# A change to a kernel

A Trainium2 kernel in Tile for eight cores. Each change is traced through the code before it is run; then its result is given, and at the end why.

## The inputs

From the reference program:

~~~python
D_MODEL = 1024
BATCH = 1
SEQ = 1024
DEPTH = 1
N_MIXERS = 3
CHUNK = 64
Q_BLOCK = 128
RMS_EPS = 1e-6
LN_EPS = 1e-5
CONV_WIDTH = D_MODEL
CONV_K = 31
FOX_HEAD_DIM = 64
FOX_HEADS = D_MODEL // FOX_HEAD_DIM
FOX_WIDTH = FOX_HEADS * FOX_HEAD_DIM
SSM_WIDTH = D_MODEL
SSM_GROUP = 16
SSM_GROUPS = SSM_WIDTH // SSM_GROUP
SSM_STATE = 64
DT_MIN = 1e-3
DT_MAX = 1e-1
N_CONV_LAYERS = len(range(0, DEPTH, N_MIXERS))
N_FOX_LAYERS = len(range(1, DEPTH, N_MIXERS))
N_SSM_LAYERS = len(range(2, DEPTH, N_MIXERS))
kernel_name = "interleaved_conv_fox_s5_trunk"
~~~

## The kernel

This version passes the check below.

~~~python
from contextlib import ExitStack
import numpy as np
import ml_dtypes
import concourse.bass as bass
from concourse import mybir
from concourse.libnrt import PhysicalAddress, logical_to_physical_core_id, get_dma_mask_from_physical
BF = mybir.dt.bfloat16
F32 = mybir.dt.float32
ACTF = mybir.ActivationFunctionType
ALU = mybir.AluOpType
ET = mybir.EngineType
GROUP = [list(range(8))]
AXES = ("core_a", "core_b", "hbm")
D = 1024
KT = 8
TAPS = 31
PIECES = ((0,), (1,), (2, 3), (4, 5), (6, 7))
ND = 5
NT = 4 * TAPS
RMS_EPS = 1e-6
LN_EPS = 1e-5
def input_shard_spec():
    return {
        "a_conv_w": (None, None, AXES),
        "a_conv_b": (None, AXES),
    }
def const_table():
    ident = np.eye(128, dtype=np.float32)
    sel = np.zeros((128, 2, 8 * ND), np.float32)
    for g in range(4):
        for tap in range(TAPS):
            for half in range(2):
                j = 30 - tap + g + 4 * half
                if j < 8 * ND:
                    sel[g * TAPS + tap, half, j] = 0.5
    chan = np.zeros((128, 16), np.float32)
    chan[np.arange(128), np.arange(128) % 16] = 1.0
    grp = np.zeros((128, 4), np.float32)
    for g in range(4):
        grp[g * TAPS:(g + 1) * TAPS, g] = 1.0
    return np.concatenate([ident, sel.reshape(128, -1), chan, grp], axis=1).astype(ml_dtypes.bfloat16)
def peers(arm):
    node = arm.node_id_4
    me = arm.logical % 8
    base = arm.logical - me
    src = logical_to_physical_core_id(arm.logical, node)
    res = []
    for r in range(8):
        d = logical_to_physical_core_id(base + r, node)
        res.append((PhysicalAddress.from_phys(d, node_id=node), get_dma_mask_from_physical(src, d)))
    return me, res
def near_far(res):
    near = [r for r in range(1, 8) if res[r][1] == 0xffff]
    return near, [r for r in range(1, 8) if r not in near]
def runs(ranks):
    spans = []
    for r in ranks:
        if spans and spans[-1][1] == r:
            spans[-1][1] = r + 1
        else:
            spans.append([r, r + 1])
    return spans
def kernel(tc, ins, outs):
    nc = tc.nc
    out = outs[0][0].rearrange("(s h) k -> s h k", h=8)
    x = ins["x"][0]
    w_in = ins["a_w_in"][0].rearrange("(kt k) n -> k kt n", k=128)
    w_out = ins["a_w_out"][0].rearrange("(b p h) n -> h p b n", b=4, h=2)
    PSUM = bass.MemoryType.PSUM
    ctab = nc.inline_tensor(const_table(), name="ctab")
    V, S, P, T = nc.vector, nc.scalar, nc.gpsimd, nc.tensor
    sync = nc.sync
    with ExitStack() as stack:
        p = stack.enter_context(tc.tile_pool(name="s", bufs=1))
        pm = stack.enter_context(tc.tile_pool(name="pm", bufs=6, space=PSUM))
        pgate = stack.enter_context(tc.tile_pool(name="pgate", bufs=2, space=PSUM))
        stack.enter_context(tc.manual_schedule(engines={ET.PE, ET.Activation, ET.DVE, ET.SP, ET.Pool}))
        def bank(name, shape, dt=F32):
            return pm.tile(shape, dt, tag="m", name=name)
        def sb(name, shape, dt=BF):
            return p.tile(shape, dt, name=name)
        pid = P.partition_id()
        xo = sb("xo", [128, D])
        wab = sb("wab", [128, KT, 2, 128])
        wg = sb("wg", [128, KT, D])
        wo = sb("wo", [128, 8, D])
        xres = sb("xres", [128, D])
        ct = sb("ct", [128, 128 + 16 * ND + 16 + 4])
        par = sb("par", [8, 128])
        cw = sb("cw", [128, 128])
        rows = sb("rows", [1, 2, D])
        lnb = sb("lnb", [1, D])
        lng = sb("lng", [128, D])
        lngp = sb("lngp", [128, 2, 8, 64])
        for arm in tc.SwitchCoreId([ET.SP], n=128):
            me = arm.logical % 8
            sync.dma_start(out=xo[:, 0:512], in_=x[me * 128:me * 128 + 128, 0:512])
            sync.dma_start(out=xo[:, 512:1024], in_=x[me * 128:me * 128 + 128, 512:1024])
            sync.dma_start(out=ct[:], in_=ctab[:, :])
            sync.dma_start(out=par[:], in_=ins["norm_g"][0].rearrange("(r c) -> r c", r=8))
            sync.dma_start(out=wab[:, :, 0, :], in_=w_in[:, :, me * 128:me * 128 + 128])
            sync.dma_start(out=wab[:, :, 1, :], in_=w_in[:, :, D + me * 128:D + me * 128 + 128])
        for g in range(4):
            P.dma_start(out=cw[g * TAPS:(g + 1) * TAPS, :], in_=ins["a_conv_w"][0])
        sync.dma_start(out=rows[0:1, 0, 0:128], in_=ins["a_conv_b"][0:1, :])
        sync.dma_start(out=lnb[:], in_=ins["a_ln_b"][0:1, :])
        S.preload_act_table_set("silu_and_others")
        ident = ct[:, 0:128]
        sel = ct[:, 128:128 + 16 * ND].rearrange("p (h j) -> p h j", h=2)
        chan = ct[:, 128 + 16 * ND:144 + 16 * ND]
        hn = [sb(f"hn{i}", [128, 8, 16, len(q), 8]) for i, q in enumerate(PIECES)]
        recv = [sb(f"recv{h}", [128, 8, 64]) for h in range(2)]
        G = sb("G", [128, 8, D])
        cc = stack.enter_context(tc.collective(replica_groups=GROUP, shared_outs=[t[:] for t in hn + recv + [G]], sems=15))
        ones = sb("ones", [1, 128])
        V.memset(ones[:], 1.0)
        mhalf = sb("mhalf", [128, 1], F32)
        V.memset(mhalf[:], -0.5)
        uT = [sb(f"uT{h}", [128, 4, 132]) for h in range(2)]
        for h in range(2):
            V.memset(uT[h][:, :, 0:4], 0.0)
        grp = sb("grp", [128, 4], F32)
        ss = sb("ss", [128, 2], F32)
        sq = sb("sq", [128, D])
        S.activation(out=sq[:, 0:512], in_=xo[:, 0:512], func=ACTF.Square, scale=D ** -0.5, accum_out=ss[:, 0:1])
        V.scalar_tensor_tensor(out=sq[:, 512:], in0=xo[:, 512:], scalar=1.0 / D, in1=xo[:, 512:], op0=ALU.mult, op1=ALU.mult,
                               accum_out=ss[:, 1:2])
        V.tensor_copy(grp[:], ct[:, 144 + 16 * ND:])
        rs = sb("rs", [128, 1], F32)
        V.tensor_scalar(out=rs[:], in0=ss[:, 0:1], scalar1=ss[:, 1:2], scalar2=RMS_EPS, op0=ALU.add, op1=ALU.add)
        rr = sb("rr", [128, 1], F32)
        P.tensor_tensor(out=rr[:], in0=rs[:], in1=mhalf[:], op=ALU.pow)
        warm = pgate.tile([128, 4, 128], F32, tag="g", name="warm")
        def warm_up(n):
            for _ in range(n):
                T.matmul(warm[:, 0, :], lhsT=ident, rhs=ident, start=True, stop=True)
        parT = pgate.tile([128, 8], BF, tag="g", name="parT")
        warm_up(8)
        T.transpose(parT[:], par[:], ident[0:8, 0:8])
        prm = sb("prm", [128, 8], F32)
        V.tensor_copy(prm[:], parT[:])
        dg = sb("dg", [128, 128])
        V.tensor_scalar(out=dg[:], in0=ident, scalar1=rr[:], scalar2=None, op0=ALU.mult)
        bd = sb("bd", [128, KT, 4, 16])
        def block_diag(g):
            V.tensor_scalar(out=bd[0:NT, :, g, :], in0=cw[0:NT, :].rearrange("p (c m) -> p m c", m=8),
                            scalar1=grp[0:NT, g:g + 1], scalar2=None, op0=ALU.mult)
        for g in range(3):
            block_diag(g)
        warm_up(4)
        hno = [sb(f"hno{i}", [128, 16, len(q), 8]) for i, q in enumerate(PIECES)]
        xT = [bank(f"xT{i}", [128, len(q), 128]) for i, q in enumerate(PIECES)]
        for i, q in enumerate(PIECES):
            for t, kt in enumerate(q):
                T.matmul(xT[i][:, t, :], lhsT=xo[:, kt * 128:(kt + 1) * 128], rhs=dg[:], start=True, stop=True)
        for i, q in enumerate(PIECES):
            for t, kt in enumerate(q):
                src = xT[i][:, t, :].rearrange("k (s h) -> k s h", h=8)
                g = prm[:, kt:kt + 1]
                if i % 2 == 0:
                    S.activation(out=hno[i][:, :, t, :], in_=src, func=ACTF.Copy, scale=g)
                else:
                    V.tensor_scalar(out=hno[i][:, :, t, :], in0=src, scalar1=g, scalar2=None, op0=ALU.mult)
        for i in range(len(PIECES)):
            inc = cc.remote_dma_broadcast_einops(
                hn[i][:].rearrange("k r s t h -> k r (s t h)"), hno[i][:].rearrange("k s t h -> k (s t h)"),
                remote_sem=cc.sems[i], repeat="R P F -> S P R F")
            cc.wait_inc(cc.sems[i], inc, acquire=[hn[i][:]])
        block_diag(3)
        for t in (wg[:, 0, 0:1], wo[:, 0, 0:1], wo[:, 4, 0:1], xres[:, 0:1], lng[:, 0:1]):
            V.tensor_copy(t, hno[3][:, 0, 1, 0:1])
        warm_up(14)
        tps = pgate.tile([128, KT, 8 * ND], F32, tag="g", name="tps")
        for b in range(KT):
            for half in range(2):
                T.matmul(tps[64 * half:64 * half + 64, b, :], lhsT=bd[0:NT, b].rearrange("p g c -> p (g c)"),
                         rhs=sel[0:NT, half, :], start=True, stop=True)
        toep = sb("toep", [128, KT * ND, 8])
        V.tensor_copy(toep[:].rearrange("p a b -> p (a b)"), tps[:].rearrange("p a b -> p (a b)"))
        for i in range(8):
            sync.dma_start(out=wg[:, i, :], in_=w_in[:, i, 2 * D:3 * D])
        for arm in tc.SwitchCoreId([ET.SP], n=128):
            me = arm.logical % 8
            sync.dma_start(out=xres[:], in_=x.rearrange("(s h) k -> h s k", h=8)[me])
        sync.dma_start(out=lng[:], in_=ins["a_ln_g"][0:1, :].broadcast_to([128, D]))
        def load_wo(n):
            for h in range(2):
                sync.dma_start(out=wo[:, 4 * h:4 * h + 4, n * 256:(n + 1) * 256], in_=w_out[h, :, :, n * 256:(n + 1) * 256])
        load_wo(0)
        th = [sb(f"th{h}", [128, 8, 64]) for h in range(2)]
        u = [sb(f"u{h}", [128, 8, 64]) for h in range(2)]
        send = [sb(f"send{h}", [128, 8, 64]) for h in range(2)]
        sgT = [sb(f"sgT{h}", [128, 4, 128]) for h in range(2)]
        gx = sb("gx", [128, KT, 128])
        st = sb("st", [128, 2, 6], F32)
        mv = sb("mv", [128, 2], F32)
        y = [sb(f"y{n}", [128, 256]) for n in range(4)]
        z = [[bank(f"z{h}{j}", [128, 4, 128]) for j in range(2)] for h in range(2)]
        def send_cols(dst, src, sem):
            inc = cc.remote_dma_broadcast_einops(dst[:], src[:], remote_sem=cc.sems[sem], rearrange="R P S F -> S P R F")
            cc.wait_inc(cc.sems[sem], inc, acquire=[dst[:]])
        def in_proj(h, i, phs=range(8)):
            for ph in phs:
                for t, kt in enumerate(PIECES[i]):
                    T.matmul(z[h][ph // 4][:, ph % 4], lhsT=hn[i][:, :, :, t, ph].rearrange("k r s -> k (r s)"),
                             rhs=wab[:, kt].rearrange("k a (c h) -> k h a c", h=2)[:, h],
                             start=(kt == 0 and ph % 4 == 0), stop=(kt == 7), skip_group_check=True)
        zg = [pgate.tile([128, 4, 128], F32, tag="g", name=f"zg{j}") for j in range(2)]
        def gate(h):
            for kt in range(KT):
                for b in range(4):
                    T.matmul(zg[h][:, b, :], lhsT=wg[:, kt, :].rearrange("k (b p h) -> k b h p", b=4, h=2)[:, b, h], rhs=gx[:, kt, :],
                             start=(kt == 0 and b == 0), stop=(kt == KT - 1), skip_group_check=True)
        def u_half(h):
            for j in range(2):
                ph = slice(4 * j, 4 * j + 4)
                S.activation(out=th[h][:, ph], in_=z[h][j][:, :, 64:], func=ACTF.Tanh, scale=0.5)
                V.scalar_tensor_tensor(out=u[h][:, ph], in0=th[h][:, ph], scalar=1.0, in1=z[h][j][:, :, 0:64], op0=ALU.add, op1=ALU.mult)
        def u_transpose(h):
            pt = [bank(f"pt{h}{j}", [128, 2, 128], BF) for j in range(2)]
            for b in range(4):
                T.transpose(pt[b // 2][:, b % 2, :], u[h][:].rearrange("p h (c b) -> p (h c) b", b=4)[:, :, b], ident)
            S.copy(uT[h][:, 0:2, 4:], pt[0][:])
            V.tensor_copy(uT[h][:, 2:4, 4:], pt[1][:])
        cv = [None, None]
        def conv(h, bs):
            if bs[0] == 0:
                conv_start(h)
            for b in bs:
                for d in range(ND):
                    T.matmul(cv[h][b // 2][:, b % 2].rearrange("p c h -> p (c h)"), lhsT=uT[h][:, b, 4 - d:132 - d],
                             rhs=W[:, (2 * b + h) * ND + d].rearrange("p c h -> p (c h)"),
                             start=False, stop=(d == ND - 1), skip_group_check=True)
        def conv_start(h):
            cv[h] = [bank(f"cv{h}{j}", [128, 2, 16, 8]) for j in range(2)]
            for b2 in range(2):
                T.matmul(cv[h][b2][:].rearrange("p b c h -> p (b c h)"), lhsT=ones[:],
                         rhs=cbr[0:1, h, 2 * b2:2 * b2 + 2].rearrange("o b c h -> o (b c h)"),
                         start=True, stop=False, skip_group_check=True)
        def conv_out(h):
            dst = send[h][:].rearrange("p h (c b) -> p h c b", b=4)
            for j in range(2):
                o, i = dst[:, :, :, 2 * j:2 * j + 2], cv[h][j][:].rearrange("p b c h -> p h c b")
                if j == 0:
                    V.tensor_copy(o, i)
                else:
                    S.copy(o, i)
            send_cols(recv[h], send[h], 5 + h)
        for h in range(2):
            in_proj(h, 0)
        W = sb("W", [128, KT * ND, 16, 8])
        def gather_phase(i):
            q = PIECES[i]
            P.tensor_copy(gx[:, q[0]:q[-1] + 1, :], hn[i][:, :, :, :, bass.ds(pid, 1)].rearrange("k r s t o -> k t (r s o)"))
        for i in range(3):
            gather_phase(i)
        for i in range(2):
            (V if i == 0 else P).tensor_tensor(
                out=W[:, 20 * i:20 * i + 20], in0=toep[:, 20 * i:20 * i + 20, None, :].broadcast_to([128, 20, 16, 8]),
                in1=chan[:, None, :, None].broadcast_to([128, 20, 16, 8]), op=ALU.mult)
        cbr = sb("cbr", [1, 2, 4, 16, 8])
        for h in range(2):
            V.tensor_copy(cbr[0:1, h], rows[0:1, 0, 0:128].rearrange("o (c b h) -> o h b c", b=4, h=2)[:, h, :, :, None].broadcast_to([1, 4, 16, 8]))
        P.tensor_copy(rows[0:1, 1, :].rearrange("o (h r c) -> o h r c", h=2, r=8),
                      lnb[:].rearrange("o (r c h) -> o h r c", r=8, h=2))
        gather_phase(3)
        gather_phase(4)
        for i in range(1, 3):
            for h in range(2):
                in_proj(h, i)
        in_proj(0, 3)
        in_proj(0, 4)
        u_half(0)
        in_proj(1, 3)
        in_proj(1, 4, range(4))
        u_transpose(0)
        in_proj(1, 4, range(4, 8))
        u_half(1)
        conv(0, range(2))
        u_transpose(1)
        conv(0, range(2, 4))
        conv_out(0)
        conv(1, range(4))
        conv_out(1)
        for n in range(1, 4):
            for t in (wo[:, 0, n * 256:n * 256 + 1], wo[:, 4, n * 256:n * 256 + 1]):
                P.tensor_copy(t, send[1][:, 0, 0:1])
            load_wo(n)
        for h in range(2):
            gate(h)
            S.activation(out=sgT[h][:], in_=zg[h][:], func=ACTF.Silu)
        V.tensor_copy(lngp[:], lng[:].rearrange("p (r c h) -> p h r c", r=8, h=2))
        for h in range(2):
            V.bn_stats(st[:, h, :], recv[h][:].rearrange("p r c -> p (r c)"))
        V.bn_aggr(mv[:], st[:].rearrange("p a b -> p (a b)"))
        ve = sb("ve", [128, 1], F32)
        V.tensor_scalar(out=ve[:], in0=mv[:, 1:2], scalar1=LN_EPS, scalar2=None, op0=ALU.add)
        lr = sb("lr", [128, 1], F32)
        P.tensor_tensor(out=lr[:], in0=ve[:], in1=mhalf[:], op=ALU.pow)
        nt = [bank(f"nt{h}", [128, 4, 128]) for h in range(2)]
        for h in range(2):
            for b in range(4):
                T.matmul(nt[h][:, b, :], lhsT=rows[0:1, 1, (4 * h + b) * 128:(4 * h + b + 1) * 128], rhs=ones[:],
                         start=(b == 0), stop=False, skip_group_check=True)
        xg = [sb(f"xg{h}", [128, 8, 64]) for h in range(2)]
        dl = sb("dl", [128, 128])
        sv = [sb(f"sv{h}", [128, 4, 128]) for h in range(2)]
        vT = [sb(f"vT{h}", [128, 4, 128]) for h in range(2)]
        warm2 = bank("warm2", [128, 4, 128])
        def warm_late(n):
            for _ in range(n):
                T.matmul(warm2[:, 0, :], lhsT=ident, rhs=ident, start=True, stop=True)
        warm_late(10)
        for h in range(2):
            V.scalar_tensor_tensor(out=xg[h][:], in0=recv[h][:], scalar=mv[:, 0:1], in1=lngp[:, h], op0=ALU.subtract, op1=ALU.mult)
            if h == 0:
                V.tensor_scalar(out=dl[:], in0=ident, scalar1=lr[:], scalar2=None, op0=ALU.mult)
            for b in range(4):
                T.matmul(nt[h][:, b, :], lhsT=xg[h][:, 2 * b:2 * b + 2, :].rearrange("p r c -> p (r c)"), rhs=dl[:],
                         start=False, stop=True, skip_group_check=True)
            warm_late(6)
            S.activation(out=sv[h][:], in_=nt[h][:], func=ACTF.Silu)
        for h in range(2):
            V.tensor_tensor(out=vT[h][:], in0=sv[h][:], in1=sgT[h][:], op=ALU.mult)
        yp = [bank(f"yp{n}", [128, 256]) for n in range(4)]
        def out_proj(ms, n):
            for m in ms:
                T.matmul(yp[n][:], lhsT=vT[m // 4][:, m % 4, :], rhs=wo[:, m, n * 256:(n + 1) * 256], start=(m == 0), stop=(m == 7))
        lo, hi = range(4), range(4, 8)
        for ms, n in ((lo, 0), (lo, 1), (hi, 0), (hi, 1), (lo, 2), (hi, 2), (lo, 3), (hi, 3)):
            out_proj(ms, n)
        for n in range(4):
            V.tensor_tensor(out=y[n][:], in0=yp[n][:], in1=xres[:, n * 256:(n + 1) * 256], op=ALU.add)
        for arm in tc.SwitchCoreId([ET.Pool], n=128):
            me, res = peers(arm)
            dst, mask = res[0]
            near, far = near_far(res)
            for n in range(4):
                if me != 0:
                    cc.remote_dma(G[:, me, n * 256:(n + 1) * 256], y[n][:], remote_sem=cc.sems[(7 if mask == 0xffff else 11) + n],
                                  pid=dst.pnc, routing_id=dst.rid, dma_engine_mask=mask)
                else:
                    for grp_, sem in ((near, 7), (far, 11)):
                        cc.wait_inc(cc.sems[sem + n], sum(bin(res[r][1]).count("1") for r in grp_),
                                    acquire=[G[:, r, n * 256:(n + 1) * 256] for r in grp_])
        for arm in tc.SwitchCoreId([ET.SP, ET.Activation], n=128):
            me, res = peers(arm)
            if me == 0:
                near, far = near_far(res)
                for n in range(4):
                    S.dma_start(out=out[:, 0, n * 256:(n + 1) * 256], in_=y[n][:])
                for kind, n in ((1, 0), (2, 0), (1, 1), (2, 1), (1, 2), (2, 2), (1, 3), (2, 3)):
                    cols = slice(n * 256, (n + 1) * 256)
                    for a, b in runs(near if kind == 1 else far):
                        sync.dma_start(out=out[:, a:b, cols], in_=G[:, a:b, cols])
~~~

## The check

Each version is built for the chip and then run in the instruction-level simulator with its race detector on. The run must end, and the outputs must be finite and agree with the reference within bounds. A version can fail by a data race, a semaphore race, a deadlock, NaN or inf, wrong values, a read of memory that it has not written, or a refusal by the build. The simulator fills memory that was never written with NaN and refuses most reads of bytes that still belong to an earlier tile. Tile gives a tile its slot at its first write; tiles of one tag take their slots in the order in which the code first writes them, while other ready work may be reordered; a deadlock over slots is found when the kernel is built.

## Change 1, to the kernel above

~~~diff
--- before.py
+++ after.py
@@ -38,7 +38,10 @@
     grp = np.zeros((128, 4), np.float32)
     for g in range(4):
         grp[g * TAPS:(g + 1) * TAPS, g] = 1.0
-    return np.concatenate([ident, sel.reshape(128, -1), chan, grp], axis=1).astype(ml_dtypes.bfloat16)
+    rep = np.zeros((128, 128), np.float32)
+    for g in range(4):
+        rep[np.arange(TAPS), g * TAPS + np.arange(TAPS)] = 1.0
+    return np.concatenate([ident, sel.reshape(128, -1), chan, grp, rep], axis=1).astype(ml_dtypes.bfloat16)
 def peers(arm):
     node = arm.node_id_4
     me = arm.logical % 8
@@ -85,9 +88,9 @@
         wg = sb("wg", [128, KT, D])
         wo = sb("wo", [128, 8, D])
         xres = sb("xres", [128, D])
-        ct = sb("ct", [128, 128 + 16 * ND + 16 + 4])
+        ct = sb("ct", [128, 276 + 16 * ND])
         par = sb("par", [8, 128])
-        cw = sb("cw", [128, 128])
+        cw = sb("cw", [TAPS, 128])
         rows = sb("rows", [1, 2, D])
         lnb = sb("lnb", [1, D])
         lng = sb("lng", [128, D])
@@ -98,10 +101,9 @@
             sync.dma_start(out=xo[:, 512:1024], in_=x[me * 128:me * 128 + 128, 512:1024])
             sync.dma_start(out=ct[:], in_=ctab[:, :])
             sync.dma_start(out=par[:], in_=ins["norm_g"][0].rearrange("(r c) -> r c", r=8))
+            sync.dma_start(out=cw[:], in_=ins["a_conv_w"][0])
             sync.dma_start(out=wab[:, :, 0, :], in_=w_in[:, :, me * 128:me * 128 + 128])
             sync.dma_start(out=wab[:, :, 1, :], in_=w_in[:, :, D + me * 128:D + me * 128 + 128])
-        for g in range(4):
-            P.dma_start(out=cw[g * TAPS:(g + 1) * TAPS, :], in_=ins["a_conv_w"][0])
         sync.dma_start(out=rows[0:1, 0, 0:128], in_=ins["a_conv_b"][0:1, :])
         sync.dma_start(out=lnb[:], in_=ins["a_ln_b"][0:1, :])
         S.preload_act_table_set("silu_and_others")
@@ -125,7 +127,7 @@
         S.activation(out=sq[:, 0:512], in_=xo[:, 0:512], func=ACTF.Square, scale=D ** -0.5, accum_out=ss[:, 0:1])
         V.scalar_tensor_tensor(out=sq[:, 512:], in0=xo[:, 512:], scalar=1.0 / D, in1=xo[:, 512:], op0=ALU.mult, op1=ALU.mult,
                                accum_out=ss[:, 1:2])
-        V.tensor_copy(grp[:], ct[:, 144 + 16 * ND:])
+        V.tensor_copy(grp[:], ct[:, 144 + 16 * ND:148 + 16 * ND])
         rs = sb("rs", [128, 1], F32)
         V.tensor_scalar(out=rs[:], in0=ss[:, 0:1], scalar1=ss[:, 1:2], scalar2=RMS_EPS, op0=ALU.add, op1=ALU.add)
         rr = sb("rr", [128, 1], F32)
@@ -136,16 +138,20 @@
                 T.matmul(warm[:, 0, :], lhsT=ident, rhs=ident, start=True, stop=True)
         parT = pgate.tile([128, 8], BF, tag="g", name="parT")
         warm_up(8)
+        cwp = bank("cwp", [128, 128])
+        T.matmul(cwp[0:NT, :], lhsT=ct[0:TAPS, 148 + 16 * ND:148 + 16 * ND + NT], rhs=cw[:], start=True, stop=True)
         T.transpose(parT[:], par[:], ident[0:8, 0:8])
+        bd = sb("bd", [128, KT, 4, 16])
+        def block_diag(g):
+            V.tensor_scalar(out=bd[0:NT, :, g, :], in0=cwp[0:NT, :].rearrange("p (c m) -> p m c", m=8),
+                            scalar1=grp[0:NT, g:g + 1], scalar2=None, op0=ALU.mult)
+        for g in range(2):
+            block_diag(g)
         prm = sb("prm", [128, 8], F32)
         V.tensor_copy(prm[:], parT[:])
         dg = sb("dg", [128, 128])
         V.tensor_scalar(out=dg[:], in0=ident, scalar1=rr[:], scalar2=None, op0=ALU.mult)
-        bd = sb("bd", [128, KT, 4, 16])
-        def block_diag(g):
-            V.tensor_scalar(out=bd[0:NT, :, g, :], in0=cw[0:NT, :].rearrange("p (c m) -> p m c", m=8),
-                            scalar1=grp[0:NT, g:g + 1], scalar2=None, op0=ALU.mult)
-        for g in range(3):
+        for g in range(2, 4):
             block_diag(g)
         warm_up(4)
         hno = [sb(f"hno{i}", [128, 16, len(q), 8]) for i, q in enumerate(PIECES)]
@@ -166,10 +172,8 @@
                 hn[i][:].rearrange("k r s t h -> k r (s t h)"), hno[i][:].rearrange("k s t h -> k (s t h)"),
                 remote_sem=cc.sems[i], repeat="R P F -> S P R F")
             cc.wait_inc(cc.sems[i], inc, acquire=[hn[i][:]])
-        block_diag(3)
         for t in (wg[:, 0, 0:1], wo[:, 0, 0:1], wo[:, 4, 0:1], xres[:, 0:1], lng[:, 0:1]):
             V.tensor_copy(t, hno[3][:, 0, 1, 0:1])
-        warm_up(14)
         tps = pgate.tile([128, KT, 8 * ND], F32, tag="g", name="tps")
         for b in range(KT):
             for half in range(2):
@@ -248,6 +252,7 @@
             send_cols(recv[h], send[h], 5 + h)
         for h in range(2):
             in_proj(h, 0)
+        warm_up(14)
         W = sb("W", [128, KT * ND, 16, 8])
         def gather_phase(i):
             q = PIECES[i]
@@ -286,6 +291,11 @@
             for t in (wo[:, 0, n * 256:n * 256 + 1], wo[:, 4, n * 256:n * 256 + 1]):
                 P.tensor_copy(t, send[1][:, 0, 0:1])
             load_wo(n)
+        nt = [bank(f"nt{h}", [128, 4, 128]) for h in range(2)]
+        for h in range(2):
+            for b in range(4):
+                T.matmul(nt[h][:, b, :], lhsT=rows[0:1, 1, (4 * h + b) * 128:(4 * h + b + 1) * 128], rhs=ones[:],
+                         start=(b == 0), stop=False, skip_group_check=True)
         for h in range(2):
             gate(h)
             S.activation(out=sgT[h][:], in_=zg[h][:], func=ACTF.Silu)
@@ -297,11 +307,6 @@
         V.tensor_scalar(out=ve[:], in0=mv[:, 1:2], scalar1=LN_EPS, scalar2=None, op0=ALU.add)
         lr = sb("lr", [128, 1], F32)
         P.tensor_tensor(out=lr[:], in0=ve[:], in1=mhalf[:], op=ALU.pow)
-        nt = [bank(f"nt{h}", [128, 4, 128]) for h in range(2)]
-        for h in range(2):
-            for b in range(4):
-                T.matmul(nt[h][:, b, :], lhsT=rows[0:1, 1, (4 * h + b) * 128:(4 * h + b + 1) * 128], rhs=ones[:],
-                         start=(b == 0), stop=False, skip_group_check=True)
         xg = [sb(f"xg{h}", [128, 8, 64]) for h in range(2)]
         dl = sb("dl", [128, 128])
         sv = [sb(f"sv{h}", [128, 4, 128]) for h in range(2)]
@@ -310,7 +315,6 @@
         def warm_late(n):
             for _ in range(n):
                 T.matmul(warm2[:, 0, :], lhsT=ident, rhs=ident, start=True, stop=True)
-        warm_late(10)
         for h in range(2):
             V.scalar_tensor_tensor(out=xg[h][:], in0=recv[h][:], scalar=mv[:, 0:1], in1=lngp[:, h], op0=ALU.subtract, op1=ALU.mult)
             if h == 0:
~~~

### Trace

1. Hunks in order.
 - `const_table` gains `rep` [128,128] as the last block.
 - `ct` becomes `[128, 276 + 16 * ND]`; `cw` becomes `[TAPS, 128]`.
 - One SP DMA inside the SP arm loads `cw`; the four Pool DMAs are removed.
 - The `grp` slice gets an explicit end.
 - A new PSUM tile `cwp` (tag "m") and a matmul fill it; `block_diag` reads `cwp`, and all four calls come before the xT matmuls.
 - `block_diag(3)` and `warm_up(14)` leave the place before `tps`; `warm_up(14)` reappears after `in_proj(h, 0)`.
 - The `nt` tiles and their bias matmuls move ahead of `gate`.
 - `warm_late(10)` is removed.

2. Table width. ND = 5, so the blocks are 128 + 80 + 16 + 4 + 128 = 356, and `276 + 16 * ND` = 356. `grp` sits at 224:228, which is the slice `144 + 16 * ND:148 + 16 * ND`, 4 columns into a [128,4] tile. `rep` starts at 228. The lhsT slice 228:352 holds NT = 124 columns. `sel` (128:208) and `chan` (208:224) are unmoved. Every table edge agrees.

3. Values of `cwp`. `rep[np.arange(TAPS), g * TAPS + np.arange(TAPS)] = 1.0` gives row t a one at columns t, 31+t, 62+t and 93+t. The product lhsT.T @ rhs is therefore `cwp[31g+t, :] = cw[t, :]`. Trips: g=0, t=0 gives row 0; g=1, t=15 gives row 46; g=3, t=30 gives row 123. The old DMAs put the same data in rows 31g to 31g+30. One nonzero product by 1.0 into fp32 is exact, so `bd` holds the former numbers.

4. Operand legality. lhsT is [31,124] and rhs [31,128], both bf16 SBUF tiles starting at partition 0; the output is 124 partitions by 512 bytes in one bank. `start=True` overwrites, so stale bits do not matter. `block_diag` reads `cwp[0:NT, :]`, exactly the rows written, as [124,8,16] into `bd[0:NT, :, g, :]` of the same shape. It is one PSUM tensor input with an SBUF fp32 pointer scalar on VectorE, which may read PSUM.

5. Does the load need a cast? The Trainium skill ties casting DMAs to the GpSimd queue, and `cw` moves from `P.dma_start` to `sync.dma_start`. The dtype of `a_conv_w` is not printed. Its neighbours `x`, `norm_g`, `a_conv_b`, `a_w_in` and `a_ln_b` all go into bf16 tiles through `sync`. Nothing printed makes `a_conv_w` different; the question stays a small unknown. The shape is [31,128], as each old destination slice shows.

6. Who writes `cw` before it is read? The SP arm issues its DMA after `par`, and the tile is written in each arm just as `par` and `ct` are. The PE matmul depends on that tile and gets a wait from Tile. `grp` is written by `V.tensor_copy` earlier in the DVE order than the first `block_diag`.

7. Cycle among PE, DVE and Pool at the start? PE: `warm_up(8)`, cwp, parT, `warm_up(4)`, then xT needing `dg`. DVE: `rs`, block_diag 0 and 1 (need cwp), prm (needs parT), `dg` (needs `rr` from Pool, which needs `rs`), block_diag 2 and 3. Neither cwp nor parT needs anything from `dg`. The chain runs forward only.

8. Tag "m", 6 slots. First writes: cwp, xT0 to xT4 make six with no wait. Next z00, z01, z10, z11 need four: cwp is released by block_diag(3), the xT tiles by the `hno` copies, all earlier in the code and independent of z. Then pt00 and pt01 fill six; `u_half(0)` has released z00 and z01 for cv00 and cv01. `u_transpose(1)` uses slots of pt0 or z1, both released by copies issued before it. cv10 and cv11 take the remaining slots.

9. Moved `nt`. By its first write all earlier "m" tiles have their last reader earlier in the code, up to `conv_out(1)`, whose DVE and ACT copies depend only on `conv(1)`, ahead on PE. So nt0 and nt1 find slots. Afterwards warm2 makes three live tiles, and yp0 to yp2 take three more. yp3 takes a slot released by warm2 or by `S.activation(out=sv[h][:], in_=nt[h][:]`, none of which waits on yp.

10. Does the long gap spoil the `nt` accumulation? Each `nt[h]` is 4 × 128 × 4 = 2048 bytes, one whole bank. b=0 with `start=True` clears the bits of that bank; b=1 to 3 overwrite their own columns and set bits. The later `xg` matmuls have `start=False` and add. What now runs between is `gate`, into pgate banks, and `warm_late`, into warm2's bank; a clear covers only the bank written, so the bias survives. `rows[0:1, 1, :]` is written by `P.tensor_copy` before `gather_phase(3)`, ahead of the moved read, and that Pool copy waits only on `lnb` and earlier Pool work. `ones` is set by the early memset.

11. Tag "g", 2 slots: warm, parT, tps, zg0, zg1. Now `warm` is still used after the first write of tps. Can tps get a slot? warm holds one until `warm_up(14)`, and that call stands behind the tps matmuls on PE, so tps would hang if it had to have warm's slot. Slots are taken from a free pool at the first write, and parT's only reader, `V.tensor_copy(prm[:], parT[:])`, stands well ahead. tps therefore takes parT's slot.

12. zg0 and zg1 need both slots: warm ends at `warm_up(14)`, tps at the `toep` copy, both before `gate`. During `warm_up(14)` DVE may read tps, but that is the other bank. The same holds for the earlier `warm_up(4)` against parT.

13. Removed waits. `block_diag(3)` and `warm_late(10)` carried no synchronisation for others; tps still depends on all four `bd` groups. warm2's first write is simply the first `warm_late(6)`. The collective semaphores and remote sends are untouched. SBUF grows by 256 bytes per partition for `ct`, against tiles far below the limit.

14. Weighing. No certain fault was found. The riskiest access is the late `warm_up(14)` holding a "g" slot across tps, closed by the prm copy that frees parT's slot. The unprinted dtype of `a_conv_w` is second. The forecast is that the version should pass.

Verdict before the run: it passes the check (chance of passing: 86 in 100).

### Result

The version passed the check.

## Why change 1 passed

A near version read memory that it had not written, or went out of bounds:

~~~text
concourse.bass_interp.WorkerFailure: Worker process crashed during simulation: 1 (exit code 1), 2 (exit code 1), 3 (exit code 1), 4 (exit code 1), 5 (exit code 1), 6 (exit code 1), 7 (exit code 1), 8 (exit code 1)
Worker 1 raised ValueError: cw_114: access pattern [[3968, 4], [1, 3968]] at element offset 0, with 2-byte elements, spans bytes [0, 7936) of each partition, counted from the tensor's first byte there, but the tensor's bytes there are [0, 256). On trn2 a run past the end does not wrap into the next partition: it lands on whatever is allocated after the tensor in the same one. Keep the access inside the tensor, or allocate one tensor that covers the whole range
[cut]
~~~

From that version to this one (the hunks that bear on the fault; one other is left out):

~~~diff
--- before.py
+++ after.py
@@ -39,5 +39,8 @@
     for g in range(4):
         grp[g * TAPS:(g + 1) * TAPS, g] = 1.0
-    return np.concatenate([ident, sel.reshape(128, -1), chan, grp], axis=1).astype(ml_dtypes.bfloat16)
+    rep = np.zeros((128, 128), np.float32)
+    for g in range(4):
+        rep[np.arange(TAPS), g * TAPS + np.arange(TAPS)] = 1.0
+    return np.concatenate([ident, sel.reshape(128, -1), chan, grp, rep], axis=1).astype(ml_dtypes.bfloat16)
 def peers(arm):
     node = arm.node_id_4
@@ -86,7 +89,7 @@
         wo = sb("wo", [128, 8, D])
         xres = sb("xres", [128, D])
-        ct = sb("ct", [128, 128 + 16 * ND + 16 + 4])
+        ct = sb("ct", [128, 276 + 16 * ND])
         par = sb("par", [8, 128])
-        cw = sb("cw", [128, 128])
+        cw = sb("cw", [TAPS, 128])
         rows = sb("rows", [1, 2, D])
         lnb = sb("lnb", [1, D])
@@ -99,5 +102,5 @@
             sync.dma_start(out=ct[:], in_=ctab[:, :])
             sync.dma_start(out=par[:], in_=ins["norm_g"][0].rearrange("(r c) -> r c", r=8))
-            sync.dma_start(out=cw[0:NT, :].rearrange("(g t) c -> g t c", g=4), in_=ins["a_conv_w"][0:1].broadcast_to([4, TAPS, 128]))
+            sync.dma_start(out=cw[:], in_=ins["a_conv_w"][0])
             sync.dma_start(out=wab[:, :, 0, :], in_=w_in[:, :, me * 128:me * 128 + 128])
             sync.dma_start(out=wab[:, :, 1, :], in_=w_in[:, :, D + me * 128:D + me * 128 + 128])
@@ -136,8 +139,10 @@
         parT = pgate.tile([128, 8], BF, tag="g", name="parT")
         warm_up(8)
+        cwp = bank("cwp", [128, 128])
+        T.matmul(cwp[0:NT, :], lhsT=ct[0:TAPS, 148 + 16 * ND:148 + 16 * ND + NT], rhs=cw[:], start=True, stop=True)
         T.transpose(parT[:], par[:], ident[0:8, 0:8])
         bd = sb("bd", [128, KT, 4, 16])
         def block_diag(g):
-            V.tensor_scalar(out=bd[0:NT, :, g, :], in0=cw[0:NT, :].rearrange("p (c m) -> p m c", m=8),
+            V.tensor_scalar(out=bd[0:NT, :, g, :], in0=cwp[0:NT, :].rearrange("p (c m) -> p m c", m=8),
                             scalar1=grp[0:NT, g:g + 1], scalar2=None, op0=ALU.mult)
         for g in range(2):
~~~

The place most easily broken is the fourfold copy of the 31 taps onto 124 partitions.

The near version did it in one DMA through `cw[0:NT, :].rearrange("(g t) c -> g t c", g=4)`. That leaves the block index as dim 0, stepping 31 × 128 = 3968 elements, and puts the rows into a later dim. The message prints exactly this, `[[3968, 4], [1, 3968]]`: a run of 3968 × 2 = 7936 bytes where the tensor holds 128 × 2 = 256.

The deciding rule is in the message, and the Trainium skill's DMA rules agree: an SBUF operand takes its partitions from dim 0 alone, and later steps run on in the same partition.

Here `sync.dma_start(out=cw[:], in_=ins["a_conv_w"][0])` writes a plain [31, 128] tile whose dim 0 is the partition. The copying moves to TensorE: `rep[np.arange(TAPS), g * TAPS + np.arange(TAPS)] = 1.0` makes `cwp` row 31g + t equal tap t, rows 0 to 123, and `block_diag` reads `cwp[0:NT, :]`, the rows written. The kernel before change 1 was protected by four DMAs, each to `cw[g * TAPS:(g + 1) * TAPS, :]`.

On a chip. No chip run of this version is shown, and a pass in the simulator leaves that open.

The trace in hindsight. The forecast was right. Step 8 misnames one release: the `z1` tiles are freed by the Tanh activation and the `V.scalar_tensor_tensor` of `u_half(1)`, not by copies; both still stand before `u_transpose(1)`, so its conclusion holds. Steps 3 and 4 decided it, with the copying matrix and the rows written; the shape in step 5 closes the load, though no step states the dim 0 rule. Step 5 rested on the unprinted dtype of `a_conv_w`; the run settles that the `sync` load builds. Step 11 rested on Tile giving `tps` the slot freed by `parT` while `warm` stays live; the pass settles that no slot deadlock arises. Recounted: 356 columns, slice 228:352, 256 more bytes for `ct`, 2048 bytes per `nt` tile.

To carry over. When a load that replicates rows over partitions is rewritten, check that dim 0 of the SBUF-side pattern alone walks the partitions, and that any matmul replacing it writes every row read later.
